# A change to a kernel

A Trainium2 kernel in raw Bass. Each change is traced through the code before it is run; then its result is given, and at the end why.

## The inputs

From the reference program:

~~~python
D_MODEL = 1024
BATCH = 1
SEQ = 1024
DEPTH = 1
SSM_GROUP = 16
SSM_GROUPS = 32
SSM_WIDTH = SSM_GROUP * SSM_GROUPS
SSM_STATE = 64
HEAD_DIM = 64
HEADS_PER_GROUP = 8
ATTN_PATTERNS = ((128, 1), (512, 4), (2048, 16))
N_ATTN_GROUPS = 3
ATTN_WIDTH = HEADS_PER_GROUP * HEAD_DIM
QKV_WIDTH = N_ATTN_GROUPS * ATTN_WIDTH
QBLK = 128
IN_WIDTH = SSM_WIDTH + 3 * QKV_WIDTH + 2 * D_MODEL
SPLIT_POINTS = (SSM_WIDTH, SSM_WIDTH + QKV_WIDTH, SSM_WIDTH + 2 * QKV_WIDTH,
                SSM_WIDTH + 3 * QKV_WIDTH, SSM_WIDTH + 3 * QKV_WIDTH + D_MODEL)
N_EXPERTS = 64
TOP_K = 8
N_EXPERT_GROUPS = 8
TOPK_GROUPS = 4
EXPERT_HIDDEN = 256
SHARED_HIDDEN = 256
ROUTED_SCALE = 2.5
DISPATCH_BLK = 128
LN_EPS = 1e-5
DEEPNORM_ALPHA = (2 * DEPTH) ** 0.25
DEEPNORM_BETA = (8 * DEPTH) ** -0.25
kernel_name = "s5_dilated_attn_gated_moe_deepnorm"
~~~

The reference program's inputs, by name, type and shape:

~~~text
x: float32 [1, 1024, 1024]
w_in: float32 [1, 1024, 7168]
b_in: float32 [1, 7168]
ssm_lam_re: float32 [1, 32, 64]
ssm_lam_im: float32 [1, 32, 64]
ssm_log_dt: float32 [1, 32]
ssm_b_re: float32 [1, 32, 64, 16]
ssm_b_im: float32 [1, 32, 64, 16]
ssm_c_re: float32 [1, 32, 16, 64]
ssm_c_im: float32 [1, 32, 16, 64]
ssm_d: float32 [1, 32, 16]
w_glu: float32 [1, 512, 512]
w_br_ssm: float32 [1, 512, 1024]
w_br_attn: float32 [1, 512, 1024]
w_out: float32 [1, 1024, 1024]
ln1_g: float32 [1, 1024]
ln1_b: float32 [1, 1024]
router_w: float32 [1, 1024, 64]
router_bias: float32 [1, 64]
exp_w_gate: float32 [1, 64, 1024, 256]
exp_w_up: float32 [1, 64, 1024, 256]
exp_w_down: float32 [1, 64, 256, 1024]
sh_w_gate: float32 [1, 1024, 256]
sh_w_up: float32 [1, 1024, 256]
sh_w_down: float32 [1, 256, 1024]
ln2_g: float32 [1, 1024]
ln2_b: float32 [1, 1024]
~~~

## The kernel

This version passes the check below. Parts that the changes do not touch are left out, as marked.

~~~python
from contextlib import ExitStack
import numpy as np
import concourse.bass as bass
from concourse import mybir
F32 = mybir.dt.float32
F32R = mybir.dt.float32r
BF16 = mybir.dt.bfloat16
FP16 = mybir.dt.float16
I32 = mybir.dt.int32
ALU = mybir.AluOpType
ACT = mybir.ActivationFunctionType
AX = mybir.AxisListType
P = 128
D = 1024
L = 1024
KD = D // P
NT = L // P
# ... lines 18 to 28 left out
ROW = DH + 2
NE, EH = 64, 256
TOPK = 8
CAP = 192
REST = 32
SETS = (CAP - P) // REST
ONE_SET = P + REST
WIDTHS = (CAP, ONE_SET, 152, 144, 136, P, 112, 96)
# ... lines 37 to 43 left out
class Chain:
    def __init__(self, eng, sem):
        self.eng, self.sem, self.base, self.n = eng, sem, 0, 0
# ... lines 47 to 49 left out
    def sync(self):
        self.eng.wait_ge(self.sem, self.base + self.n)
# ... lines 52 to 55 left out
        self.before, self.n, self.per_turn = self.base + self.n, 0, per_turn
        self.base = self.before + i * per_turn
    def next_loop(self):
        assert self.n == self.per_turn, (self.n, self.per_turn)
        self.base, self.n = self.before, 0
    def end_loop(self, turns):
        assert self.n == self.per_turn, (self.n, self.per_turn)
        self.base, self.n = self.before + turns * self.per_turn, 0
# ... lines 64 to 67 left out
class Memory:
# ... lines 69 to 79 left out
    def sb(self, name, shape, dt=F32):
        return self.stack.enter_context(self.nc.sbuf_tensor(name, shape, dt))
    def ps(self, name, shape, dt=F32):
# ... lines 83 to 86 left out
def constants(nc, m):
# ... lines 88 to 94 left out
    def write_ident(pool):
# ... lines 96 to 98 left out
        pool.affine_select(out=ident, in_=ident, compare_op=ALU.not_equal, fill=1.0, base=0,
                           pattern=[[-1, P]], channel_multiplier=1).then_inc(c["ident_ready"], 1)
    def write_masks(pool):
        ch = Chain(pool, chain_sem)
# ... lines 103 to 105 left out
        ch(pool.iota(odd, pattern=[[-1, P]], base=0, channel_multiplier=1, allow_small_or_imprecise_dtypes=True))
# ... lines 107 to 112 left out
        ch(pool.affine_select(out=band, in_=band, compare_op=ALU.is_ge, fill=-NEG, base=0,
                              pattern=[[1, 2 * P]], channel_multiplier=-1))
        ch(pool.affine_select(out=pair, in_=pair, compare_op=ALU.is_ge, fill=-NEG, base=0,
                              pattern=[[-1, P]], channel_multiplier=1))
        ch.sync()
        ch(pool.affine_select(out=band, in_=band, compare_op=ALU.is_ge, fill=-NEG, base=P,
                              pattern=[[-1, 2 * P]], channel_multiplier=1))
# ... lines 120 to 164 left out
        ch.do(stt(out=ph, in0=n, scalar=-part, in1=ph, op0=ALU.mult, op1=ALU.add))
# ... lines 166 to 169 left out
        ch(stt(out=sn, in0=sn, scalar=SIN[j], in1=sq, op0=ALU.add, op1=ALU.mult))
        ch.do(stt(out=cs, in0=cs, scalar=COS[j], in1=sq, op0=ALU.add, op1=ALU.mult))
    ch.do(stt(out=sn, in0=sn, scalar=SIN[6], in1=ph, op0=ALU.add, op1=ALU.mult))
    ch(stt(out=cs, in0=cs, scalar=COS[6], in1=sn, op0=ALU.add, op1=ALU.mult))
# ... lines 174 to 193 left out
class FirstWeights:
# ... lines 195 to 200 left out
        self.qk_raw, self.both = by_k(self.raw[:, 0:1024]), self.raw[:, 1024:2048].rearrange("p (a b) -> p a b", a=4)
# ... lines 202 to 208 left out
    def columns(self, n):
        which, h = n % 2, n // 2
# ... lines 211 to 221 left out
    def split_lo(self, dve):
        dve.wait_ge(self.hi_made, 1)
        dve.scalar_tensor_tensor(out=self.q_lo, in0=self.qk_raw, scalar=-LO, in1=self.q_hi.bitcast(F32),
                                 op0=ALU.mult, op1=ALU.subtract).then_inc(self.lo_made, 1)
def mixer_input(nc, m, cst, io, xT_hi, xT_lo, keep, scr, first):
    with ExitStack() as stack:
# ... lines 228 to 510 left out
        def opening_vector(dve):
            ch = Chain(dve, dve_ch)
            def split_lo(k):
                dve.wait_ge(w_hi_made, k + 1)
                dve.tensor_tensor(w_lo[:, k % WR, :], w_raw[:, k % RAW, :], w_hi[:, k % WR, :].bitcast(F32),
                                  ALU.subtract).then_inc(w_lo_made, 1)
# ... lines 517 to 634 left out
def attention(nc, m, cst, io, xT_hi, xT_lo, keep, scr, first, late, merged, opening, out_first):
    with ExitStack() as stack:
# ... lines 637 to 653 left out
        both = first.both
# ... lines 655 to 673 left out
        shift_ready, exp_ready, wts_ready, o_used, y_ready, wts_sem, parts_sem = (
            a.sem("mg_" + n) for n in ("shift", "exp", "wts", "o_used", "y_ready", "wts_chain", "parts_chain"))
# ... lines 676 to 699 left out
        def block_cols(g, blk, before=False):
# ... lines 701 to 774 left out
        def sp_store(sp, g, hp, half):
            cols = slice(2 * ROW * hp, 2 * ROW * hp + 2 * ROW)
# ... lines 777 to 795 left out
        def act_split(act, n):
            which, h = n % 2, n // 2
# ... lines 798 to 801 left out
            if h:
                act.wait_ge(proj_done, 4 * (h - 1) + 2 * which + 2)
            act.activation(qk_hi[which], raw_of(n), ACT.Copy, scale=1.0 if which else -LO).then_inc(qk_hi_made, 1)
        def dve_split(dve, n):
            which = n % 2
# ... lines 807 to 813 left out
        def pe_project(pe, step, h):
            quarter, part = divmod(step, 4)
            which, half = divmod(quarter, 2)
            if part == 0:
                if half == 0:
                    pe.wait_ge(qk_lo_made, 2 * h + which + 1)
# ... lines 820 to 830 left out
        def act_high(act, h, which, half):
# ... lines 832 to 839 left out
            for h2 in range(2):
                rows = rows_of(h2)
                act.activation(half_out(two[h2][rows, :], g, half), half_in(ps_p[rows, half, :], g), ACT.Identity,
                               bias=bias_of(which, h, rows)).then_inc(proj_hi, 1)
# ... lines 844 to 1087 left out
        def dve_shift(dve, ch, n):
            hp, half, units = half_of(n)
            shift, _, _, _, low, _ = weights(n)
# ... lines 1091 to 1096 left out
            dve.tensor_tensor(shift[:, :, 2], own, low, ALU.subtract).then_inc(shift_ready, 1)
        def act_shift(act, n):
            shift, raised, _, _, _, _ = weights(n)
# ... lines 1100 to 1102 left out
            act.activation(raised.rearrange("p b g h -> p (b g h)"), shift.rearrange("p b g h -> p (b g h)"), ACT.Exp, scale=-1.0).then_inc(exp_ready, 1)
# ... lines 1104 to 1147 left out
        bank = lambda b: ps_all[:, b, :]
# ... lines 1149 to 1261 left out
        def pe_tail(pe):
# ... lines 1263 to 1273 left out
            for n in range(8):
                if n >= 2:
                    pe.wait_ge(z_sig, n - 1)
                c, cols = n % 4, half(n // 4)
# ... lines 1278 to 1304 left out
        def split_lo(dve, w, n):
            dve.wait_ge(hi_made[w], n)
            dve.tensor_tensor(lo[w][:, :, :], raw[w], hi[w][:, :, :].bitcast(F32), ALU.subtract).then_inc(lo_made[w], 1)
# ... lines 1308 to 1375 left out
        def dve_products(dve, j, more, last=False):
            whole = merged[:, bass.ds(j, 1), :].rearrange("p o t -> p (o t)")
            slots = lambda h: bank(h).rearrange("p (s t) -> p s t", s=4)
            dve.wait_ge(sig_made[0], 2 * j + 2)
            for h in range(2):
                dve.wait_ge(done[2], 2 * j + h + 1)
                out = merged[:, bass.ds(j, 1), :].rearrange("p o (t s) -> p (o s) t", s=NT)[:, 4 * h:4 * h + 4, :]
                dve.tensor_tensor(out, slots(BANK[2] + h), by_slot(sig[:, 0, :], h), ALU.mult).then_inc(prod_made, 1)
# ... lines 1384 to 1388 left out
            for h in range(1 if last else 2):
                dve.wait_ge(done[3], 2 * j + h + 1)
                dve.tensor_tensor(by_slot(sig[:, 1, :], h), slots(BANK[3] + h), by_slot(sig[:, 1, :], h), ALU.mult).then_inc(out_made, 1)
# ... lines 1392 to 1558 left out
def sets_of(width):
    return -(-max(width - P, 0) // REST)
def set_rows(r, width):
    return slice(P + REST * r, min(P + REST * r + REST, width))
class ItemRows:
    def __init__(self, m, merged, scr, act):
        flat = merged[:, :, :].rearrange("p a b -> p (a b)")
        self.pos_m = flat[:, 4096:4608].rearrange("p (s e) -> p s e", s=NT)
        self.gates = flat[:, 4608:5376].bitcast(BF16).rearrange("p (s e c) -> p s e c", s=NT, e=NE)
        self.item_base = flat[:, 5376:5376 + ITEMS]
        self.item_e, self.loops = m.sb("item_e", [1, ITEMS], I32), m.sb("loops", [1, len(WIDTHS)], I32)
        self.act = act
# ... lines 1571 to 1581 stand in the diff
        self.idx_f = m.sb("e_idx_f", [P, 2, 1 + SETS])
        self.ld = [[m.sem(f"ld_e{j}{w}") for w in range(3)] for j in range(2)]
        self.gathered = [m.sem("gathered_0"), m.sem("gathered_1")]
        self.rest_gathered = [[m.sem(f"rest_gathered_{j}{r}") for r in range(SETS)] for j in range(2)]
        self.acc_out = [m.sem(f"acc_out{j}") for j in range(4)]
        self.patterns, self.sel_ready, self.sums_done, self.idx_made, self.pool_held = (
            m.sem("it_" + n) for n in ("patterns", "sel", "sums", "idx", "pool_held"))
        quarter = lambda t: t.rearrange("t (q c) -> (t q) c", q=4)
        self.x_rows = (scr["x1"], quarter(scr["x1"]))
    def second_set(self, m):
# ... lines 1592 to 1603 stand in the diff
        ch(pool.memset(info[:, :, 2], 1.0))
        ch(pool.iota(dummy[:, 0:1], pattern=[[0, 1]], base=L, channel_multiplier=1, **exact))
        ch(pool.iota(neg_slot[:, 0:1], pattern=[[0, 1]], base=0, channel_multiplier=-1, **exact))
        ch(pool.memset(times[:, 0:1], 1.0))
        ch(pool.memset(times[:, 1:1 + SETS], 4.0))
        ch.sync()
        for q in range(4):
            rows = slice(REST * q, REST * q + REST)
            ch.do(pool.iota(dummy[rows, 1:1 + SETS], pattern=[[4 * REST, SETS]], base=4 * (L + P) + q, channel_multiplier=4, **exact))
            ch.do(pool.iota(neg_slot[rows, 1:1 + SETS], pattern=[[-4 * REST, SETS]], base=-4 * P, channel_multiplier=-4, **exact))
# ... lines 1614 to 1618 left out
    def gather(self, pool, n, j, width):
# ... lines 1620 to 1624 left out
        for r in range(sets_of(width)):
# ... lines 1626 to 1628 left out
    def select(self, dve, chi, n, width):
        e = dve.value_load(self.item_e[0:1, bass.ds(n, 1)], min_val=0, max_val=NE - 1)
        chi.do(dve.tensor_tensor(self.place[:, :], self.pos_m[:, :, bass.ds(e, 1)].rearrange("p s o -> p (s o)"),
# ... lines 1632 to 1641 stand in the diff
        pe.wait_ge(self.idx_made, n)
        for s in range(NT):
# ... lines 1644 to 1650 stand in the diff
        dve.wait_ge(self.sums_done, n + 1)
        tt = dve.tensor_tensor
        col = lambda i: ps[:, i:i + 8 * SETS + 1:8]
        known, number = self.idx_f[:, 0, :], self.idx_f[:, 1, :]
        chi(tt(known, col(2), self.neg_slot[:, :], ALU.mult))
        chi(dve.tensor_reduce(self.gate_new[j][:, :], ps[:, 0:8 + 8 * SETS].rearrange("p (c i) -> p c i", i=8)[:, :, 3:6], AX.X, ALU.add))
        chi.do(dve.tensor_copy(number, col(0)))
        chi(tt(known, known, self.dummy[:, :], ALU.add))
        chi.do(tt(number, number, col(1), ALU.add))
        chi.do(tt(number, number, self.times[:, :], ALU.mult))
        tt(self.idx[j][:, :], known, number, ALU.add).then_inc(self.idx_made, 1)
def project_and_route(nc, m, cst, io, merged, it, scr, out_first):
    with ExitStack() as stack:
        a = Memory(nc, stack)
        act_hi, act_lo = it.act
        w_hi, w_lo = a.sb("wo_hi", [P, KD, D], F32R), a.sb("wo_lo", [P, KD, D], F32R)
        w_raw = a.sb("wo_raw", [P, 2, D])
        sh_raw = a.sb("sh_raw", [P, 2, D])
        flat = merged[:, :, :].rearrange("p a b -> p (a b)")
        x1 = [flat[:, D * n:D * n + D] for n in (0, 1)] + [flat[:, 5888 + D * n:5888 + D * n + D] for n in (0, 1)]
        x_in = [flat[:, 2048:3072], flat[:, 3072:4096], w_raw[:, 0, :], w_raw[:, 1, :]]
        slot_of = (0, 1, 2, 3, 0, 1, 0, 1)
        rows = lambda s: x_in[slot_of[s]]
# ... lines 1674 to 1681 stand in the diff
        d_hi, d_lo = w_hi[:, 4:6, :], w_lo[:, 4:6, :]
        h_hi, h_lo = w_hi[:, 6:8, :], w_lo[:, 6:8, :]
        whole = lambda t: t[:, :, :].rearrange("p a b -> p (a b)").rearrange("p (k n) -> p k n", k=KD)
        raw = [whole(sh_raw), whole(w_raw)]
        d_raw = sh_raw[:, :, :]
# ... lines 1687 to 1693 stand in the diff
        W = (P, NT, NE)
        table = lambda n: flat[:, 5888 + 512 * n:5888 + 512 * n + 512].rearrange("p (s e) -> p s e", s=NT)
        score, sel, key, gates = (table(n) for n in range(4))
        t64 = gain[:, :].rearrange("p (j s e) -> p j s e", j=2, s=NT)
        top2 = shift[:, 0:512].rearrange("p (s g e) -> p s g e", s=NT, g=8)
        left = shift[:, 512:1024].rearrange("p (s e) -> p s e", s=NT)
        grp = flat[:, 7936:8192].rearrange("p (j s g) -> p j s g", j=4, s=NT)
        bias = a.sb("rt_bias", [P, NE])
# ... lines 1702 to 1704 left out
        mask = a.sb("rt_mask", [P, NT, NE], BF16)
        tri, ones = a.sb("rt_tri", [P, P], BF16), a.sb("rt_ones", [P, P], BF16)
        onesf, trif = a.sb("rt_onesf", [NE, P]), a.sb("rt_trif", [NE, NE])
        slot_n, ecol = a.sb("rt_slot", [P, P]), a.sb("rt_ecol", [NE, P])
        cnt = a.sb("rt_cnt", [NE, 4])
        NX = (L - 1) // CAP
        over, big, place = a.sb("rt_over", [NE, NX]), a.sb("rt_big", [NE, NX]), a.sb("rt_place", [NE, NX])
        NC = len(WIDTHS)
        at_most, kind, where, piece_n = a.sb("rt_at_most", [NE, NC + 1]), a.sb("rt_kind", [NE, NC + 2]), a.sb("rt_where", [NE, NC + 3]), a.sb("rt_piece", [NE, NX])
        onehot = w_raw[0:NE, 0, 0:(NX + 1) * P].rearrange("p (j n) -> p j n", j=NX + 1)
        base_c = a.sb("rt_base", [NE, NX + 1])
        base_w = [base_c[:, j:j + 1].broadcast_to((NE, P)) for j in range(NX + 1)]
        sizes, upto, pairs = (a.sb("rt_" + n, [P, NC]) for n in ("sizes", "upto", "pairs"))
        it.second_set(a)
        ps = a.ps("ps_wo", [P, 4, 2, 512])
        ps_t, ps_l = ps[:, 2], ps[:, 3]
        ps_s = ps[:, 0:2].rearrange("p a b c -> p (a b) c")
        ps_r = ps_t[:, 0, :].rearrange("p (s e) -> p s e", s=NT)
        ps_pos, ps_cnt, ps_tab, ps_it = ps_l[:, 1, :], ps_l[:, 0, 0:32], ps_t[:, 1, :], ps_t[:, 0, 0:8 + 8 * SETS]
        mh, ml, wh, wl, ld_w = out_first.mh, out_first.ml, out_first.wh, out_first.wl, out_first.ld_w
        names = ("done", "read", "eps", "summed", "centred", "squared", "root", "ready",
                 "ld_rows", "turned", "x_hi", "x_lo", "ld_r", "ld_b", "ld_d", "r_hi", "r_lo", "sh_hi", "sh_lo",
                 "logits_done", "logits_copied", "r_done", "score", "mask", "pos_done", "cnt_done", "over", "place_done",
                 "place_ready", "tab_done", "tab_ready", "gates", "pieces", "gu_done", "silu", "h", "h_hi", "h_lo", "dn_done", "acc",
                 "rt_patterns", "dve_ch", "pool_ch", "dve_idx")
        (done, read, eps_ready, summed, centred, squared, root, ready,
         ld_rows, turned, x_hi_made, x_lo_made, ld_r, ld_b, ld_d, r_hi_made, r_lo_made, sh_hi_made, sh_lo_made,
         logits_done, logits_copied, r_done, score_ready, mask_ready, pos_done, cnt_done, over_ready, place_done,
         place_ready, tab_done, tab_ready, gates_ready, pieces_made, gu_done, silu_made, h_made, h_hi_made, h_lo_made, dn_done, acc_ready,
# ... lines 1734 to 1739 left out
        it.shares = acc_ready
# ... lines 1741 to 1748 left out
        def routing_sync(sp):
            def load_x(s):
                sp.dma_start(rows(s), x_d[:, s, :]).then_inc(ld_x[slot_of[s]], 16)
            for j in range(KD):
# ... lines 1753 to 1756 left out
                if j == 3:
                    sp.wait_ge(out_first.cleared, 1)
                    sp.dma_start(r_raw[:, :, :], by_k("router_w")).then_inc(ld_r, 16)
                    sp.dma_start(bias[:, :], io["router_bias"].broadcast_to((P, NE))).then_inc(ld_b, 16)
                    sp.dma_start(raw[0], by_k("sh_w_gate")).then_inc(ld_sh[0], 16)
                    for t, src in ((gain, io["ln1_g"]), (shift, io["ln1_b"])):
                        sp.dma_start(t[:, :], src.broadcast_to((P, D))).then_inc(ld_rows, 16)
# ... lines 1764 to 1778 left out
            sp.wait_ge(sh_lo_made, 1)
            sp.dma_start(d_raw, io["sh_w_down"][0].rearrange("(c p) n -> p c n", p=P)).then_inc(ld_d, 16)
            def load_back(i):
# ... lines 1782 to 1788 stand in the diff
            load_weights(sp, io, it, 0, 0, (0, 1))
            for i in range(NT):
                sp.wait_ge(acc_ready, i + 1)
                sp.dma_start(acc_d[:, SHARES[i], :], acc[acc_at(i)]).then_inc(acc_out[acc_at(i)], 16)
# ... lines 1793 to 1799 left out
        def routing_pool(pool):
# ... lines 1801 to 1804 left out
            ch(pool.memset(onesf[:, :], 1.0))
            ch(pool.memset(trif[:, :], 1.0))
            ch(pool.iota(slot_n[:, :], pattern=[[1, P]], base=0, channel_multiplier=0, allow_small_or_imprecise_dtypes=True))
            ch(pool.iota(piece_n[:, :], pattern=[[1, NX]], base=1, channel_multiplier=0, allow_small_or_imprecise_dtypes=True))
            ch(pool.memset(at_most[:, 0:1], 1.0))
            ch(pool.memset(at_most[:, NC:NC + 1], 0.0))
            ch(pool.memset(it.item_e[:, :], 0))
            ch(pool.iota(ecol[:, :], pattern=[[0, P]], base=0, channel_multiplier=1, allow_small_or_imprecise_dtypes=True))
            ch.sync()
            for j in range(NX + 1):
                ch.do(pool.memset(base_c[:, j:j + 1], float(CAP * j - EMPTY)))
            ch.do(pool.affine_select(out=low8[:, :, :], in_=low8[:, :, :], compare_op=ALU.is_gt, fill=0.0, base=0,
                                     pattern=[[1, 8], [-1, 8]], channel_multiplier=0))
            ch.do(pool.affine_select(out=tri[:, :], in_=tri[:, :], compare_op=ALU.is_gt, fill=0.0, base=0,
                                     pattern=[[1, P]], channel_multiplier=-1))
            ch.do(pool.affine_select(out=trif[:, :], in_=trif[:, :], compare_op=ALU.is_gt, fill=0.0, base=0,
                                     pattern=[[1, NE]], channel_multiplier=-1))
# ... lines 1822 to 1834 left out
            for n in range(2):
                it.gather(pool, n, n, CAP)
        def routing_tensor(pe, read_end):
            ends = []
            def product(s, j):
# ... lines 1840 to 1844 left out
                for hf in range(2):
                    ins = mm3(pe, ps[:, pair, hf, :], act_hi[:, j, P * s:P * s + P], act_lo[:, j, P * s:P * s + P],
# ... lines 1847 to 1862 left out
            def logits(half):
# ... lines 1864 to 1866 left out
                    pe.wait_ge(read, 4)
                cols = slice(512 * half, 512 * half + 512)
                for k in range(KD):
# ... lines 1870 to 1882 stand in the diff
                                  act_hi[:, k, cols], act_lo[:, k, cols], k == 0, k == KD - 1)
                if 1 in which:
                    ins.then_inc(gu_done, 1)
            def down(s):
                if s >= 2:
                    pe.wait_ge(acc_ready, s - 1)
                tile = slice(P * SHARES[s], P * SHARES[s] + P)
                for half in range(2):
                    for c in range(2):
                        ins = mm3(pe, ps_s[:, 2 * (s % 2) + half, :], h_hi[:, c, tile], h_lo[:, c, tile],
                                  d_hi[:, c, 512 * half:512 * half + 512], d_lo[:, c, 512 * half:512 * half + 512], c == 0, c == 1)
# ... lines 1894 to 1914 left out
            gate_up(0, (0,))
# ... lines 1916 to 1919 left out
            for s in range(NT):
                ins = pe.transpose(ps_r[:, s, :], logits_T[:, P * s:P * s + P], ident[0:NE, 0:NE])
            ins.then_inc(r_done, 1)
            gate_up(0, (1,))
            gate_up(1)
            pe.wait_ge(mask_ready, 1)
            pe.wait_ge(pat_ready, 1)
            for s in range(NT):
                ins = pe.matmul(ps_pos[:, NE * s:NE * s + NE], tri[:, :], mask[:, s, :], start=(s == 0), stop=(s == NT - 1),
                                skip_group_check=True)
                if s + 1 < NT:
                    later = mask[:, s, :].unsqueeze(1).broadcast_to((P, NT - 1 - s, NE))
                    ins = pe.matmul(ps_pos[:, NE * (s + 1):NE * NT], ones[:, :], later, start=False, stop=False, skip_group_check=True)
            ins.then_inc(pos_done, 1)
# ... lines 1934 to 1957 stand in the diff
                if j == KD - 1:
                    act.wait_ge(out_first.last_row, 1)
                act.activation(tiles_of(act_hi[:, j, :]), tokens_of(merged[:, j, :]), ACT.Copy).then_inc(mh, 1)
# ... lines 1961 to 1974 left out
            def statistics(s):
# ... lines 1976 to 1980 left out
                act.activation(cell(s, NEG_MEAN), cell(s, SUM), ACT.Copy, scale=-1.0 / D).then_inc(centred, 1)
# ... lines 1982 to 1984 left out
                act.activation(cell(s, ROOT), cell(s, SQUARES), ACT.Sqrt, bias=cell(0, EPS), scale=1.0 / D).then_inc(root, 1)
# ... lines 1986 to 2012 left out
            act.activation(logits_T[:, 0:512], ps_l[0:NE, 0, :], ACT.Copy).then_inc(logits_copied, 1)
# ... lines 2014 to 2016 left out
            act.activation(logits_T[:, 512:1024], ps_l[0:NE, 1, :], ACT.Copy).then_inc(logits_copied, 1)
# ... lines 2018 to 2021 left out
            for n in range(4):
                act.wait_ge(gu_done, n + 1)
                if n:
                    act.wait_ge(h_made, n)
# ... lines 2026 to 2028 left out
                act.wait_ge(h_made, n + 1)
                act.activation(h_hi[:, n // 2, 512 * (n % 2):512 * (n % 2) + 512], h[:, :], ACT.Copy).then_inc(h_hi_made, 1)
        def routing_vector(dve):
            ch, chi = Chain(dve, dve_sem), Chain(dve, dve_idx_sem)
# ... lines 2033 to 2045 left out
            def residual(s):
# ... lines 2047 to 2049 left out
                dve.scalar_tensor_tensor(out=rows(s), in0=rows(s), scalar=ALPHA, in1=ps[:, pair].rearrange("p h n -> p (h n)"),
                                         op0=ALU.mult, op1=ALU.add).then_inc(read, 1)
            def normal(s):
# ... lines 2053 to 2056 left out
                ch(dve.scalar_tensor_tensor(out=rows(s), in0=rows(s), scalar=cell(s, NEG_MEAN), in1=gain[:, :], op0=ALU.add, op1=ALU.mult))
# ... lines 2058 to 2062 left out
                dve.scalar_tensor_tensor(out=by_chunk(x1_of(s)), in0=by_row(rows(s)), scalar=cell(s, SCALE), in1=by_row(shift[:, :]),
# ... lines 2064 to 2070 left out
            def split_lo(w, out, src, high):
                dve.wait_ge(sh_hi_made, w + 1)
                tt(out, src, high.bitcast(F32), ALU.subtract).then_inc(sh_lo_made, 1)
# ... lines 2074 to 2092 left out
            residual(7)
            rows_lo(5)
            split_lo(0, lo[0], raw[0], hi[0])
            normal(7)
# ... lines 2097 to 2108 stand in the diff
            dve.wait_ge(score_ready, 1)
            dve.wait_ge(ld_b, 16)
            dve.wait_ge(pat_ready, 1)
            ch.do(tt(sel, score, bias[:, :].unsqueeze(1).broadcast_to(W), ALU.add))
            for s in range(NT):
                for g in range(8):
                    ch(dve.max(top2[:, s, g, :], sel[:, s, 8 * g:8 * g + 8]))
# ... lines 2116 to 2122 left out
            ch.do(tt(eq, other, mine, ALU.is_equal))
# ... lines 2124 to 2129 left out
            ch.do(tt(view(key), view(sel), gm.unsqueeze(3).broadcast_to(G), ALU.mult))
# ... lines 2131 to 2134 left out
            for s in range(NT):
                ch(dve.match_replace(sel[:, s, :], top8[:, s, :], key[:, s, :], 2 * NEG))
            ch.sync()
            chosen = t64[:, 0, :, :]
            ch.do(ts(chosen, sel, 1.5 * NEG, 0.0, ALU.is_lt, ALU.add))
            dve.tensor_copy(mask[:, :, :], chosen).then_inc(mask_ready, 1)
            ch.do(tt(gates, score, chosen, ALU.mult))
            ch.do(dve.tensor_reduce(tot[:, 0, :], gates, AX.X, ALU.add))
# ... lines 2143 to 2151 stand in the diff
                ch(ts(at_most[:, n + 1:n + 2], cnt[:, 0:1], width + 0.5, 0.0, ALU.is_lt, ALU.add))
            for j in range(NX):
                ch(ts(over[:, j:j + 1], cnt[:, 0:1], CAP * (j + 1) + 0.5, 0.0, ALU.is_gt, ALU.add))
                ch(ts(big[:, j:j + 1], cnt[:, 0:1], CAP * (j + 1) + WIDTHS[-1] + 0.5, 0.0, ALU.is_gt, ALU.add))
            ch.sync()
            ch(tt(kind[:, 0:NC], at_most[:, 0:NC], at_most[:, 1:NC + 1], ALU.subtract))
# ... lines 2158 to 2168 stand in the diff
            ch.do(dve.tensor_copy(sizes[:, :], total[:, 0:NC]))
            ch(tt(sizes[:, 0:1], sizes[:, 0:1], total[:, NC:NC + 1], ALU.add))
            ch.do(tt(sizes[:, last:NC], sizes[:, last:NC], total[:, NC + 1:NC + 2], ALU.add))
            ch.do(dve.tensor_copy(upto[:, :], sizes[:, :]))
            for n in range(1, NC):
                ch.do(tt(upto[:, n:n + 1], upto[:, n:n + 1], upto[:, n - 1:n], ALU.add))
            ch(ts(pairs[:, :], upto[:, :], 0.5, 0.25, ALU.mult, ALU.add))
            ch.do(tt(where[:, 0:NC], upto[0:NE, :], sizes[0:NE, :], ALU.subtract))
            ch(ts(pairs[:, :], pairs[:, :], ROUND, -ROUND, ALU.add, ALU.add))
            ch.do(tt(where[:, NC + 1:NC + 2], where[:, last:NC], total[0:NE, last:NC], ALU.add))
            ch(tt(where[:, 0:NC], where[:, 0:NC], rank[:, 0:NC], ALU.add))
            ch(tt(where[:, NC + 1:NC + 2], where[:, NC + 1:NC + 2], rank[:, NC + 1:NC + 2], ALU.add))
            ch.do(dve.tensor_copy(where[:, NC:NC + 1], total[0:NE, 0:1]))
            ch(tt(where[:, NC:NC + 1], where[:, NC:NC + 1], rank[:, NC:NC + 1], ALU.add))
            ch(ts(pairs[:, 0:1], pairs[:, 0:1], 1.0, 0.0, ALU.max, ALU.add))
            ch.do(tt(where[:, 0:NC], where[:, 0:NC], kind[:, 0:NC], ALU.mult))
            ch(tt(where[:, NC:NC + 1], where[:, NC:NC + 1], where[:, NC + 1:NC + 2], ALU.subtract))
            ch.do(dve.tensor_reduce(where[:, NC + 2:NC + 3], where[:, 0:NC], AX.X, ALU.add))
            for n in range(1, NC):
                ch.do(dve.scalar_tensor_tensor(out=pairs[:, n:n + 1], in0=pairs[:, n - 1:n], scalar=2.0 if n == last else 1.0,
                                               in1=pairs[:, n:n + 1], op0=ALU.add, op1=ALU.max))
            ch.do(ts(place[:, :], piece_n[:, :], where[:, NC:NC + 1], None, ALU.add))
            ch(tt(place[:, :], place[:, :], big[:, :], ALU.mult))
            ch(dve.tensor_copy(it.loops[0:1, 0:last], pairs[0:1, 0:last]))
            ch.do(ts(it.loops[0:1, last:NC], pairs[0:1, last:NC], -1.0, 0.0, ALU.add, ALU.add))
            ch(ts(place[:, :], place[:, :], where[:, NC + 1:NC + 2], None, ALU.add))
            ch(ts(it.item_base[:, P:ITEMS], slot_n[:, 0:ITEMS - P], 0.0, EMPTY, ALU.mult, ALU.add))
            ch(ts(onehot[:, 0, :], slot_n[0:NE, :], where[:, NC + 2:NC + 3], None, ALU.is_equal))
            ch.sync()
            for j in range(NX):
# ... lines 2199 to 2212 stand in the diff
                if s >= 4:
                    dve.wait_ge(acc_out[acc_at(s)], 16)
                dve.scalar_tensor_tensor(out=by_row(acc[acc_at(s)]), in0=by_chunk(back[slot_at(s)]), scalar=ALPHA,
                                         in1=by_row(ps_s[:, 2 * (s % 2):2 * (s % 2) + 2, :].rearrange("p h n -> p (h n)")),
                                         op0=ALU.mult, op1=ALU.add).then_inc(acc_ready, 1)
# ... lines 2218 to 2233 stand in the diff
    src = [io["exp_w_gate"][0].rearrange("e (q k) n -> q e (k n)", k=KD), io["exp_w_up"][0].rearrange("e (q k) n -> q e (k n)", k=KD)]
    for w in range(2):
        if w in which:
            sp.dma_start(it.raw[j][w].unsqueeze(1), src[w][:, bass.ds(e, 1), :]).then_inc(it.ld[j][w], 16)
    if 2 in which:
        sp.dma_start(it.raw[j][2].unsqueeze(1), io["exp_w_down"][0].rearrange("e (p c) n -> p e (c n)", c=2)[:, bass.ds(e, 1), :]).then_inc(it.ld[j][2], 16)
def experts(nc, m, cst, io, scr, it, ln2, merged, out, routing):
    with ExitStack() as stack:
        a = Memory(nc, stack, m)
        QD = D // 4
# ... lines 2244 to 2248 left out
        xT = a.sb("xe", [P, KD, CAP])
        silu, h = a.sb("e_silu", [P, 2, CAP]), a.sb("e_h", [P, 2, CAP])
        h_hi, h_lo = a.sb("e_h_hi", [P, 2, P], F32R), a.sb("e_h_lo", [P, 2, P], F32R)
        y_main = [a.sb(f"y_main_{j}", [P, D]) for j in range(2)]
        y_rest = [[a.sb(f"y_rest_{j}{r}", [P, QD]) for r in range(SETS)] for j in range(2)]
        gate = [a.sb(f"gate_{j}", [P, 1 + SETS]) for j in range(2)]
        out_idx = [a.sb(f"out_idx_{j}", [P, 1 + SETS], I32) for j in range(2)]
        ps_gu = a.ps("ps_gu", [P, 4, 512])
        ps_t = a.ps("ps_xt", [P, 512])
        ps_y = a.ps("ps_ye", [P, 3, 512])
        ps_it = ps_t[:, 2 * P:2 * P + 8 + 8 * SETS]
        (hi_made, lo_made, gu_done, silu_made, h_ready, h_hi_made, h_made, turned, x_by_act, x_by_dve, y_done, y_evac, idx_kept, dve_idx_sem) = (
# ... lines 2261 to 2265 left out
        rest_out = [[a.sem(f"rest_out_{j}{r}") for r in range(SETS)] for j in range(2)]
# ... lines 2267 to 2287 left out
        def by_class(end):
            return ([(width, end[n - 1] if n else 0, end[n]) for n, width in enumerate(WIDTHS)],
                    (end[len(RESTS) - 1], end[0]), end[-1])
        with nc.Block() as block:
            @block.sync
            def _(sp):
                routing_sync(sp)
                def load(n, j, width):
                    e = sp.value_load(it.item_e[0:1, bass.ds(n, 1)], min_val=0, max_val=NE - 1)
# ... lines 2297 to 2311 left out
                for name, row in (("gain", io["ln2_g"]), ("shift", io["ln2_b"])):
                    sp.dma_start(ln2[name][:, :], row.broadcast_to((P, D))).then_inc(ln2["loaded"], 16)
# ... lines 2314 to 2360 left out
            def _(pe):
# ... lines 2362 to 2379 left out
                def turn(n, j, width, ahead1, ahead2, pair, rests):
# ... lines 2381 to 2384 left out
                    if width >= ONE_SET:
                        pe.wait_ge(more_by_act, n + 1 if width > ONE_SET else 2 * rests[1] + 1)
# ... lines 2387 to 2416 left out
                    for half in range(2):
                        cols = slice(512 * half, 512 * half + 512)
                        for c in range(2):
                            if half == 0:
                                pe.wait_ge(h_made, 2 * n + c + 1)
# ... lines 2422 to 2496 left out
            def _(dve):
                routing_vector(dve)
                tt = dve.tensor_tensor
                chi = Chain(dve, dve_idx_sem)
                def split_lo(n, j):
                    for piece in range(2):
                        dve.wait_ge(hi_made, 2 * n + piece + 1)
                        tt(piece_of(lo[j], piece), piece_of(raw[j][DOWN], piece), piece_of(hi[j], piece).bitcast(F32),
                           ALU.subtract).then_inc(lo_made, 1)
# ... lines 2506 to 2520 left out
                def hidden(n, c, width):
# ... lines 2522 to 2528 left out
                    tt(h_lo[:, c, 0:rows], h[:, c, 0:rows], h_hi[:, c, 0:rows].bitcast(F32), ALU.subtract).then_inc(h_made, 1)
# ... lines 2530 to 2554 left out
class OutputNorm:
# ... lines 2556 to 2574 left out
    def statistics(self, act):
# ... lines 2576 to 2582 left out
        def centre(s):
            act.wait_ge(self.summed, s)
            act.activation(part(s, self.NEG_MEAN), part(s, self.SUM), ACT.Copy, scale=-1.0 / D).then_inc(self.centred, 1)
# ... lines 2586 to 2588 left out
        def root_of(s):
            if s:
                act.wait_ge(self.squared, s)
                act.activation(part(s, self.ROOT), part(s, self.SQUARES), ACT.Sqrt, bias=part(0, self.EPS), scale=1.0 / D).then_inc(self.root, 1)
# ... lines 2593 to 2602 left out
    def apply(self, dve):
        part, rows, ln2 = self.part, self.rows, self.ln2
        ch = Chain(dve, self.dve_sem)
# ... lines 2606 to 2615 left out
        for s in range(NT):
# ... lines 2617 to 2622 left out
            dve.scalar_tensor_tensor(out=rows[:, s, :], in0=rows[:, s, :], scalar=part(s, self.SCALE),
                                     in1=ln2["shift"][:, :], op0=ALU.mult, op1=ALU.add).then_inc(self.ready, 1)
def hybrid_layer(nc, io, scr, out):
    with ExitStack() as stack:
# ... lines 2627 to 2647 left out
        it = ItemRows(m, merged, scr, early_act)
        parts = project_and_route(nc, m, cst, io, merged, it, scr, out_first)
        ln2 = {"gain": m.sb("ln2_gain", [P, D]), "shift": m.sb("ln2_shift", [P, D]), "loaded": m.sem("ln2_loaded")}
# ... lines 2651 to 2688 left out
~~~

## The check

Each version is built for the chip and then run in the instruction-level simulator with its race detector on. The run must end, and the outputs must be finite and agree with the reference within bounds. A version can fail by a data race, a semaphore race, a deadlock, NaN or inf, wrong values, a read of memory that it has not written, or a refusal by the build. The simulator fills memory that was never written with NaN and refuses most reads of bytes that still belong to an earlier tile.

## Change 1, to the kernel above

~~~diff
--- before.py
+++ after.py
@@ -1571,11 +1571,10 @@
         self.raw = [[m.sb(f"w_raw_{j}{w}", [P, 2048])[:, :] for w in range(3)] for j in range(2)]
         self.x_main = [m.sb(f"x_main_{j}", [P, D])[:, :] for j in range(2)]
         self.x_rest = [[m.sb(f"x_rest_{j}", [P, D // 4])[:, :]] for j in range(2)]
-        self.sel = m.sb("e_sel", [P, NT, 2 * P], BF16)
-        m.sb("act_end", [P, 512])
+        m.sb("act_end", [P, 1536])
         self.gate_new = [m.sb(f"gate_new_{j}", [P, 1 + SETS]) for j in range(2)]
         self.idx = [m.sb(f"idx_{j}", [P, 1 + SETS], I32) for j in range(2)]
-        self.slots = m.sb("e_slots", [P, 2 * P], BF16)
+        self.slots = m.sb("e_slots", [P, (1 + SETS) * P], BF16)
         self.place = m.sb("e_place", [P, NT])
         self.info = m.sb("e_info", [P, NT, 6], BF16)
         self.dummy, self.neg_slot, self.times = (m.sb("e_" + n, [P, 1 + SETS]) for n in ("dummy", "neg_slot", "times"))
@@ -1592,12 +1591,15 @@
         more = m.sb("x_rest_more", [P, 2, D // 4])
         for j in range(2):
             self.x_rest[j].append(more[:, j, :])
-        self.sel_more, self.slots_more = m.sb("e_sel_more", [P, NT, P], BF16), m.sb("e_slots_more", [P, P], BF16)
+    def selection(self, m):
+        home = m.sb("e_sel", [P, 2 * D])
+        self.sel = home[:, 0:NT * (1 + SETS) * P // 2].bitcast(BF16).rearrange("p (s n) -> p s n", s=NT)
+        return home
     def write_patterns(self, pool, ch):
         slots, info, dummy, neg_slot, times = self.slots, self.info, self.dummy, self.neg_slot, self.times
         exact = {"allow_small_or_imprecise_dtypes": True}
-        for r, quarters in enumerate((slots[:, P:2 * P], self.slots_more[:, :])):
-            ch(pool.iota(quarters, pattern=[[0, 4], [1, REST]], base=P + REST * r, channel_multiplier=0, **exact))
+        for r in range(SETS):
+            ch(pool.iota(slots[:, P * (1 + r):P * (2 + r)], pattern=[[0, 4], [1, REST]], base=P + REST * r, channel_multiplier=0, **exact))
         ch(pool.iota(slots[:, 0:P], pattern=[[1, P]], base=0, channel_multiplier=0, **exact))
         ch(pool.iota(info[:, :, 0], pattern=[[0, NT]], base=-L, channel_multiplier=NT, **exact))
         ch(pool.iota(info[:, :, 1], pattern=[[1, NT]], base=0, channel_multiplier=0, **exact))
@@ -1632,10 +1634,8 @@
                                  self.item_base[:, bass.ds(n, 1)].broadcast_to((P, NT)), ALU.subtract))
         dve.tensor_copy(self.info[:, :, 3:6], self.gates[:, :, bass.ds(e, 1), :].rearrange("p s o c -> p s (o c)"))
         for s in range(NT):
-            slots = 2 * P if width > P else P
+            slots = P * (1 + sets_of(width))
             ins = dve.tensor_scalar(self.sel[:, s, 0:slots], self.slots[:, 0:slots], self.place[:, s:s + 1], None, ALU.is_equal)
-            if width > ONE_SET:
-                ins = dve.tensor_scalar(self.sel_more[:, s, :], self.slots_more[:, :], self.place[:, s:s + 1], None, ALU.is_equal)
         ins.then_inc(self.sel_ready, 1)
     def sums(self, pe, ps, n, width):
         pe.wait_ge(self.sel_ready, n + 1)
@@ -1644,7 +1644,7 @@
             ins = pe.matmul(ps[:, 0:6], self.sel[:, s, 0:P], self.info[:, s, :], start=(s == 0), stop=(s == NT - 1))
         for r in range(sets_of(width)):
             for s in range(NT):
-                ins = pe.matmul(ps[:, 8 + 8 * r:14 + 8 * r], (self.sel_more[:, s, :] if r else self.sel[:, s, P:2 * P]), self.info[:, s, :],
+                ins = pe.matmul(ps[:, 8 + 8 * r:14 + 8 * r], self.sel[:, s, P * (1 + r):P * (2 + r)], self.info[:, s, :],
                                 start=(s == 0), stop=(s == NT - 1))
         ins.then_inc(self.sums_done, 1)
     def indices(self, dve, chi, ps, n, j):
@@ -1674,8 +1674,8 @@
         x1_of = lambda s: x1[s % 4]
         acc, back = [x_in[0], x_in[1], x_in[2], x_in[3]], [x1[0], x1[1], sh_raw[:, 0, :], sh_raw[:, 1, :]]
         acc_at = lambda i: (0, 1, 2, 3, 2, 3, 0, 1)[i]
-        SHARES = (4, 5, 0, 1, 2, 3, 6, 7)
-        slot_at = lambda i: (0, 1, 2, 3)[i % 4]
+        SHARES = (0, 1, 4, 5, 2, 3, 6, 7)
+        slot_at = lambda i: (2, 3, 0, 1)[i % 4]
         logits_T = x_in[0][0:NE, :]
         part_w = lambda t, i: t[:, 2 * i:2 * i + 2, :].rearrange("p a b -> p (a b)").rearrange("p (k n) -> p k n", k=KD)
         hi, lo = [part_w(w_hi, i) for i in range(2)], [part_w(w_lo, i) for i in range(2)]
@@ -1687,7 +1687,8 @@
         r_raw, r_hi, r_lo = a.sb("router_raw", [P, KD, NE]), a.sb("router_hi", [P, KD, NE], F32R), a.sb("router_lo", [P, KD, NE], F32R)
         junk = a.sb("ln1_junk", [P, D])
         h, silu = junk[:, 0:L // 2], junk[:, L // 2:L]
-        gain, shift = a.sb("ln1_gain", [P, D]), a.sb("ln1_shift", [P, D])
+        rows_of_norm = it.selection(a)
+        gain, shift = rows_of_norm[:, 0:D], rows_of_norm[:, D:2 * D]
         agg = a.sb("ln1_agg", [P, NT, 8])
         SUM, NEG_MEAN, SQUARES, ROOT, SCALE, EPS = range(6)
         cell = lambda s, j: agg[:, s, j:j + 1]
@@ -1782,7 +1783,7 @@
                 sp.wait_ge(stored[SHARES[i] % 4], 16 * (1 + SHARES[i] // 4))
                 sp.dma_start(back[slot_at(i)], x1_d[:, SHARES[i], :]).then_inc(ld_back[slot_at(i)], 16)
             sp.wait_ge(sh_lo_made, 3)
-            for i in (2, 3):
+            for i in (0, 1):
                 load_back(i)
             sp.wait_ge(tab_ready, 1)
             sp.wait_ge(gu_done, 4)
@@ -1870,13 +1871,15 @@
                     ins = mm3(pe, ps_l[0:NE, half, :], r_hi[:, k, :], r_lo[:, k, :], act_hi[:, k, cols], act_lo[:, k, cols],
                               k == 0, k == KD - 1)
                 ins.then_inc(logits_done, 1)
-            def gate_up(n, which=(0, 1)):
+            def gate_up(n, which=(0, 1), between=None):
                 c, cols = n // 2, slice(512 * (n % 2), 512 * (n % 2) + 512)
                 if n >= 2:
                     pe.wait_ge(h_made, n - 1)
                 else:
                     pe.wait_ge(read, 7 + n)
                 for w in which:
+                    if w and between:
+                        between()
                     pe.wait_ge(sh_lo_made, w + 1)
                     for k in range(KD):
                         ins = mm3(pe, ps_s[:, 2 * (n % 2) + w, :], hi[w][:, k, P * c:P * c + P], lo[w][:, k, P * c:P * c + P],
@@ -1934,24 +1937,28 @@
             for s in range(NT):
                 ins = pe.matmul(ps_cnt[0:NE, 0:1], mask[:, s, :], ones[:, 0:1], start=(s == 0), stop=(s == NT - 1))
             ins.then_inc(cnt_done, 1)
-            gate_up(2)
-            pe.wait_ge(over_ready, 1)
-            pe.matmul(ps_cnt[0:NE, 8:8 + NC + 2], trif[:, :], kind[:, :], start=True, stop=True)
-            pe.matmul(ps_cnt[:, 20:20 + NC + 2], onesf[:, :], kind[:, :], start=True, stop=True).then_inc(place_done, 1)
-            gate_up(3)
-            pe.wait_ge(place_ready, 1)
-            for n, w in ((0, None), (1, base_w)):
-                cols = slice(P * n, P * n + P)
-                for j in range(NX + 1):
-                    ins = pe.matmul(ps_tab[:, cols], ecol[:, :] if w is None else base_w[j], onehot[:, j, :],
-                                    start=(j == 0), stop=(j == NX))
-            ins.then_inc(tab_done, 1)
-            pe.wait_ge(h_lo_made, 4)
+            def ranks():
+                pe.wait_ge(over_ready, 1)
+                pe.matmul(ps_cnt[0:NE, 8:8 + NC + 2], trif[:, :], kind[:, :], start=True, stop=True)
+                pe.matmul(ps_cnt[:, 20:20 + NC + 2], onesf[:, :], kind[:, :], start=True, stop=True).then_inc(place_done, 1)
+            def item_table():
+                pe.wait_ge(place_ready, 1)
+                for n, w in ((0, None), (1, base_w)):
+                    cols = slice(P * n, P * n + P)
+                    for j in range(NX + 1):
+                        ins = pe.matmul(ps_tab[:, cols], ecol[:, :] if w is None else base_w[j], onehot[:, j, :],
+                                        start=(j == 0), stop=(j == NX))
+                ins.then_inc(tab_done, 1)
+            gate_up(2, between=ranks)
+            gate_up(3, between=item_table)
+            pe.wait_ge(h_lo_made, 3)
             pe.wait_ge(sh_lo_made, 3)
             for s in range(NT):
+                if s == 2:
+                    pe.wait_ge(h_lo_made, 4)
                 down(s)
-                if s == 1 or s == 3:
-                    it.sums(pe, ps_it, s // 2, CAP)
+                if s == 0 or s == 3:
+                    it.sums(pe, ps_it, s // 3, CAP)
             return ends
         def routing_scalar(act):
             for j in range(1, KD):
@@ -2097,12 +2104,13 @@
             rows_lo(6)
             rows_lo(7)
             split_lo(1, lo[1], raw[1], hi[1])
-            def share(n):
+            def gated(n):
                 dve.wait_ge(silu_made, n + 1)
                 if n:
                     dve.wait_ge(h_hi_made, n)
                     dve.wait_ge(h_lo_made, n)
                 tt(h[:, :], silu[:, :], ps_s[:, 2 * (n % 2) + 1, :], ALU.mult).then_inc(h_made, 1)
+            def gated_lo(n):
                 dve.wait_ge(h_hi_made, n + 1)
                 cols = slice(512 * (n % 2), 512 * (n % 2) + 512)
                 tt(h_lo[:, n // 2, cols], h[:, :], h_hi[:, n // 2, cols].bitcast(F32), ALU.subtract).then_inc(h_lo_made, 1)
@@ -2143,9 +2151,7 @@
             ch.do(dve.reciprocal(tot[:, 1, :], tot[:, 0, :]))
             ch.do(ts(tot[:, 1, :], tot[:, 1, :], 2.5, 0.0, ALU.mult, ALU.add))
             tt(gates, gates, tot[:, 1, :].unsqueeze(2).broadcast_to(W), ALU.mult).then_inc(gates_ready, 1)
-            share(0)
-            split_lo(2, d_lo, d_raw, d_hi)
-            share(1)
+            gated(0)
             dve.wait_ge(cnt_done, 1)
             ch.do(dve.tensor_copy(cnt[:, 0:1], ps_cnt[0:NE, 0:1]))
             for n, width in enumerate(WIDTHS[1:]):
@@ -2158,11 +2164,14 @@
             ch(dve.tensor_reduce(cnt[:, 1:2], over[:, :], AX.X, ALU.add))
             ch.do(dve.tensor_reduce(kind[:, NC:NC + 1], big[:, :], AX.X, ALU.add))
             tt(kind[:, NC + 1:NC + 2], cnt[:, 1:2], kind[:, NC:NC + 1], ALU.subtract).then_inc(over_ready, 1)
+            gated_lo(0)
+            split_lo(2, d_lo, d_raw, d_hi)
+            gated(1)
             dve.wait_ge(pos_done, 1)
             ch.do(ts(t64[:, 1, :, :], ps_pos.rearrange("p (s e) -> p s e", s=NT), 1.0, 0.0, ALU.add, ALU.add))
             ch.do(tt(t64[:, 1, :, :], t64[:, 1, :, :], chosen, ALU.mult))
             ch.do(ts(it.pos_m, t64[:, 1, :, :], -1.0, 0.0, ALU.add, ALU.add))
-            share(2)
+            gated_lo(1)
             dve.wait_ge(place_done, 1)
             rank, total = ps_cnt[0:NE, 8:8 + NC + 2], ps_cnt[:, 20:20 + NC + 2]
             last = NC - 1
@@ -2199,14 +2208,15 @@
                 ch(ts(onehot[:, j + 1, :], slot_n[0:NE, :], place[:, j:j + 1], over[:, j:j + 1], ALU.is_equal, ALU.mult))
             ch.sync()
             dve.sem_inc(place_ready, 1)
-            share(3)
+            gated(2)
+            gated_lo(2)
             dve.wait_ge(tab_done, 1)
             ch(dve.tensor_copy(it.item_e[:, 0:P], ps_tab[0:1, 0:P]))
             ch.do(ts(it.item_base[:, 0:P], ps_tab[:, P:2 * P], EMPTY, 0.0, ALU.add, ALU.add))
             dve.sem_inc(tab_ready, 1)
             def add_share(s):
                 dve.wait_ge(dn_done, s + 1)
-                if s < 2:
+                if s in (2, 3):
                     dve.wait_ge(turned, 2 * NT)
                 else:
                     dve.wait_ge(ld_back[slot_at(s)], 16 * (s // 4 + (1 if slot_at(s) >= 2 else 0)))
@@ -2218,16 +2228,20 @@
             dve.wait_ge(it.patterns, 1)
             dve.wait_ge(pieces_made, 1)
             it.select(dve, chi, 0, CAP)
+            gated(3)
+            gated_lo(3)
             add_share(0)
+            it.indices(dve, chi, ps_it, 0, 0)
             add_share(1)
-            it.indices(dve, chi, ps_it, 0, 0)
             it.select(dve, chi, 1, CAP)
             add_share(2)
             add_share(3)
             it.indices(dve, chi, ps_it, 1, 1)
+            add_share(4)
+            add_share(5)
             it.select(dve, chi, 2, CAP)
-            for s in range(4, NT):
-                add_share(s)
+            add_share(6)
+            add_share(7)
         return routing_sync, routing_tensor, routing_scalar, routing_vector, routing_pool
 def load_weights(sp, io, it, n, j, which):
     e = sp.value_load(it.item_e[0:1, bass.ds(n, 1)], min_val=0, max_val=NE - 1)
~~~

### Trace

1. The hunks, in order.
 - `ItemRows`: `e_sel` leaves the outer memory, `act_end` grows from 512 to 1536 columns, and `e_slots` grows to (1 + SETS) * P.
 - `second_set`/`selection`: `sel_more` and `slots_more` go. `selection` makes `home` [P, 2048] fp32, with `sel` as a BF16 view of it. `write_patterns` fills the wider `slots`.
 - `select` and `sums`: one `sel` slice per set replaces the two-buffer form.
 - `SHARES`, `slot_at`: token tiles and back slots are permuted.
 - `gain`, `shift`: both become halves of `home`.
 - SP: the first `load_back` calls are for shares 0 and 1.
 - PE: `gate_up` takes `between`; `ranks` and `item_table` move inside it; the wait before `down` falls to `h_lo_made` 3, with 4 at s == 2; `sums` runs after s = 0 and s = 3.
 - DVE: `share` splits into `gated` and `gated_lo`, both reordered; `add_share`'s resident case is s in (2, 3); `select`, `indices` and the shares are reordered.

2. Space. SETS = (192 - 128) // 32 = 2. The old `e_sel` was 8 * 256 BF16 = 1024 fp32 columns, so 1024 + 512 = 1536, exactly the new `act_end`. The raw weights (12288), `x_main` (2048), `x_rest` (512) and 1536 make 16384 columns, the size of two [P, 8, 1024] fp32 tensors, so the filler keeps its end. `slots` grows by 256 bytes; `sel_more` and `slots_more` release 2304 bytes in the inner memory. No growth of note there.

3. Does `sel` fit `home`? 8 * 384 BF16 are 1536 fp32 columns out of 2048. The view covers `gain` and the first 512 columns of `shift`, hence `t64` and `top2`, but not `left`. `select(0)` is issued after the last printed use of `t64`, `ch.do(ts(it.pos_m, ...))`, which is waited for. `gain` and `shift` are read by DVE in `normal`, long before. Whether the experts' tiles reach `home` depends on lines 2244 to 2248, which are left out, so nothing rests on that.

4. `sel` indices. For width 192, `sets_of` is 2, so `slots` = 384: all columns are written before `sel_ready`. `sums` reads 0:128, 128:256 and 256:384. For width 128 only 0:128 is written and read. `select(1)` follows `indices(0)`, whose `dve.wait_ge(self.sums_done, n + 1)` covers the PE reads. Closed.

5. Back slots. Shares 0 to 7 are tokens 0, 1, 4, 5, 2, 3, 6, 7 in slots 2, 3, 0, 1, 2, 3, 0, 1. Tokens 4 and 5 still stand in `x1[0]` and `x1[1]` (`x1_of` is s % 4), which are slots 0 and 1, so s in (2, 3) needs no load. Share 0 waits `ld_back[2]` >= 16; share 4 waits for 16 * (1 + 1) = 32; share 6 waits `ld_back[0]` >= 16 * (1 + 0) = 16. The initial loads fill `sh_raw` after `sh_lo_made` 3, when `d_raw` has been split. The counts match one load each; the later load calls stand in lines 1793 to 1799, left out.

6. Is there a cycle? DVE runs `gated(0)` (gu_done 1), then waits `cnt_done`, which PE issues before `gate_up(2)`. `over_ready` follows. PE in `gate_up(2)` needs h_made 1, then `ranks` needs `over_ready`: both made. DVE `gated(1)` needs gu_done 2, made. `gated_lo(1)` needs `h_hi_made` 2, which ACT makes after h_made 2. `place_done` comes from `ranks`. PE in `gate_up(3)` needs h_made 2, then `place_ready`, which DVE makes without needing gu_done 3 or 4. `gated(2)` follows gu_done 3; `tab_done` and gu_done 4 follow. No cycle on the printed lines.

7. Is `h` safe now that the share is split? `gated(1)` waits `h_hi_made` 1 and `h_lo_made` 1, and `gated_lo(0)` precedes it. `gated(2)` follows `gated_lo(1)`, and `gated(3)` follows `gated_lo(2)`. The read in `gated_lo(n)` is ordered after the write in `gated(n)` by ACT's `act.wait_ge(h_made, n + 1)` and its `h_hi_made`. Safe.

8. Data for `down`. n = 0 and 2 give columns 0:512 of chunks 0 and 1; n = 1 and 3 give 512:1024. `h_lo_made` 3 therefore covers tokens 0:512, all that shares 0 and 1 (token tiles 0 and 1) read. Share 2 is token tile 4, columns 512:640, and waits for 4. The operands are ready.

9. What about the PSUM outputs of `down`? It writes `ps_s[:, 2 * (s % 2) + half, :]`, so s = 0 takes banks 0 and 1, and s = 1 takes banks 2 and 3. `gate_up(n)` writes `ps_s[:, 2 * (n % 2) + w, :]`: n = 2 took banks 0 and 1, n = 3 took 2 and 3.
 - s = 0: `h_lo_made` 3 follows `gated(2)`, the last reader of bank 1, and its `silu_made` wait covers silu 2. Ordered.
 - s = 1: bank 3 is read by `gated(3)` through `tt(h[:, :], silu[:, :], ps_s[:, 2 * (n % 2) + 1, :], ALU.mult)`, with n = 3. The removed wait was `h_lo_made` 4 before the loop, which stood after that read.

10. Can some other wait hold `down(1)` back? Its own wait is `if s >= 2: pe.wait_ge(acc_ready, s - 1)`, so none at s = 1. Between `down(0)` and `down(1)` stands `it.sums(pe, ps_it, 0, CAP)`, which waits `sel_ready` 1 and `idx_made` 0. The first is raised by the last instruction of `select(0)`, and DVE issues `gated(3)` after it. The second holds from the start. The new `h_lo_made` 4 wait comes only at s == 2. No chain leads from `gated(3)` to `down(1)`.

11. In time: DVE ends `select(0)` and raises `sel_ready` to 1. PE then runs 8 + 16 small matmuls and goes straight to twelve-odd matmul calls into banks 2 and 3. DVE meanwhile waits `silu_made` 4 and reads 512 columns of bank 3. Both touch all 128 partitions. The Trainium skill's PSUM page says a TensorE write and a VectorE read of one bank and quadrant at once is a collision that the hardware does not arbitrate. Even without overlap in time, `down(1)` could overwrite the `gate_up(3)` product that `gated(3)` needs.

12. Remaining places. `add_share(2)` writes `acc[2]`, the bytes of `onehot`, after DVE has waited `tab_done`: ordered. `add_share(4)` waits `acc_out[2]` >= 16 for share 2's store. `indices(0)` after `add_share(0)` waits `sums_done` 1, and PE issues that after `down(0)` without needing share 1. `sums(1)` needs `sel_ready` 2, raised before `add_share(2)`; `down(3)` ahead of it needs `acc_ready` 2, raised earlier still. Nothing new.

13. Weighing. The missing order between `down(1)` on PE and `gated(3)` on DVE in bank 3 exists on every schedule, and the race detector judges order rather than luck. Wrong values would be a consequence of the same overlap, met later. The forecast is a data race on PSUM bank 3 of `ps_s`.

Verdict before the run: it fails with a data race (chance of passing: 4 in 100).

### Result

The version failed with a data race.

~~~text
PsumBankConflict: PSUM bank conflict (core 0): PE WRITE(ps_wo) and the earlier Activation READ(ps_wo) both use PSUM bank 2, partitions 0-31, and nothing orders them: the earlier instruction is Activation instruction #745 and engine PE is only synchronized with Activation instructions through #744.
Prior Instruction I-14511 : ACT Activation wait:S[pr_h]>=3 out=[dt.float32@ln1_junk_set+512:[[1024, 128], [1, 512]]] in=[dt.float32@ps_wo_set+1024:[[4096, 128], [1, 512]], 0, 1, 0] func=ActivationFunctionType.Silu  update:S[pr_silu]++1
Current Instruction I-12229 :  PE Matmult out=[dt.float32@ps_wo_set+1024:[[4096, 128], [1, 512]]] in=[dt.float32r@wo_hi_set+4096:[[8192, 128], [1, 512]], dt.float32r@wo_hi_set+6272:[[8192, 128], [1, 128]]] start_tensor_calc=True stop_tensor_calc=False tile_size=(128, 128) tile_position=(0, 0) 
~~~

## Trying a fix

Steps 9 and 10 found the missing order for `down(1)`. The message meets its other half: column 1024 is bank 2, read by the Silu of n = 3 (`pr_h` >= 3), #745, past PE's #744. A wait for `h_made` 4 covers both banks, through `silu_made` 4.

~~~diff
--- before.py
+++ after.py
@@ -1955,4 +1955,6 @@
             pe.wait_ge(sh_lo_made, 3)
             for s in range(NT):
+                if s == 1:
+                    pe.wait_ge(h_made, 4)
                 if s == 2:
                     pe.wait_ge(h_lo_made, 4)
~~~

`gated(3)` raises `h_made` to 4 after its `silu_made` 4 wait, so the Silu read of bank 2 and its own read of bank 3 both precede `down(1)`. It needs only `gu_done` 4 and earlier shares, never `down(1)`, so no cycle forms; the count ends at 4. What remains is a fault hidden so far, chiefly the experts' tiles reaching `home`, whose layout is left out, or a later load into a back slot. Chance of passing: 84 in 100.

The patched version passed the check.

The pass confirms that a wait for `h_made` 4 before `down(1)` closes the fault; the patched version was not run on a chip. It cures it: `down(1)` can no longer overlap the last Silu or `gated(3)`, while `down(0)` and `sums(0)` still can. The forecast's "It needs only `gu_done` 4 and earlier shares" is false: on DVE `gated(3)` also stands behind the waits for `tab_done`, `it.patterns` and `pieces_made`.

## Why change 1 failed

The rule is in the message ("nothing orders them") and the Trainium skill's PSUM page: two engines on one bank and quadrant at once collide, and nothing arbitrates. Before the change, the wait on `h_lo_made` 4 ahead of the loop protected both banks that `down(1)` writes.

On a chip. If the accesses meet on hardware, the run may end in an error and the read may return wrong data; on PE, `down(0)` and 24 small matmuls stand between `gate_up(3)` and `down(1)`, so likely they seldom do (not run).

The trace in hindsight. The forecast of a data race was right, and steps 9 and 10 decided it. Step 13, "a data race on PSUM bank 3 of `ps_s`", missed the reported pair: that is PE against ACT on bank 2, since `down(1)` writes half 0 first. For s = 1, step 9 listed only `gated(3)` and passed over the Silu that reads the other bank. Step 3 left the experts' reuse of `home` to lines left out, and step 5 the later loads; the patched version's pass shows no simulator fault there.

To carry over. When a wait before a loop is weakened and its full value moved to a later trip, list for each earlier trip the operands it reads, the PSUM banks it writes and every engine that last read or wrote them, ACT as well as DVE, and find the order that still covers each of those accesses.
